# A change to a kernel

A Trainium2 kernel in raw Bass. Each change is traced through the code before it is run; then its result is given, and at the end why.

## The inputs

From the reference program:

~~~python
D_MODEL = 1024
BATCH = 1
SEQ = 512
DEPTH = 2
GRID_W = 64
CTX_LEN = 256
MIX_WIDTH = D_MODEL
RET_WIDTH = MIX_WIDTH // 2
RET_HEADS = 8
RET_HEAD_DIM = RET_WIDTH // RET_HEADS
FOURIER_WIDTH = MIX_WIDTH // 4
FOURIER_GROUPS = 4
CONV_WIDTH = MIX_WIDTH // 4
CONV_GROUPS = 4
CHUNK = 128
ROPE_BASE = 10000.0
FFN_HIDDEN = ((8 * D_MODEL // 3 + 127) // 128) * 128
EPS = 1e-6
Q0 = 0
K0 = Q0 + RET_WIDTH
V0 = K0 + RET_WIDTH
G0 = V0 + RET_WIDTH
F0 = G0 + RET_WIDTH
CB0 = F0 + FOURIER_WIDTH
CC0 = CB0 + CONV_WIDTH
CH0 = CC0 + CONV_WIDTH
IN_WIDTH = CH0 + CONV_WIDTH
kernel_name = 'hybrid_retention_fourier_shortconv_dit'
_drawn_inputs = setup_inputs
def setup_inputs(seed: int = 0) -> dict:
    key = jax.random.key(seed)
    ks = jax.random.split(key, 14)
    f32 = jnp.float32
    def nrm(k, shape, scale):
        return jax.random.normal(k, shape, f32) * scale
    base = np.log(2.0 ** (5.0 + np.arange(RET_HEADS)) - 1.0).astype(np.float32)
    return {
        'x': nrm(ks[0], (BATCH, SEQ, D_MODEL), 1.0),
        'c': nrm(ks[1], (BATCH, D_MODEL), 1.0),
        'ctx': nrm(ks[2], (BATCH, CTX_LEN, D_MODEL), 1.0),
        'c_ctx': nrm(ks[3], (D_MODEL,), 1.0),
        'w_mod': nrm(ks[4], (DEPTH, D_MODEL, 6 * D_MODEL), D_MODEL ** -0.5),
        'b_mod': nrm(ks[5], (DEPTH, 6 * D_MODEL), 0.02),
        'w_in': nrm(ks[6], (DEPTH, D_MODEL, IN_WIDTH), D_MODEL ** -0.5),
        'ret_decay_logit': jnp.asarray(base) + nrm(ks[7], (DEPTH, 2, RET_HEADS), 0.1),
        'mix_conv_w': nrm(ks[8], (DEPTH, 3, CONV_WIDTH), 3 ** -0.5),
        'w_out': nrm(ks[9], (DEPTH, MIX_WIDTH, D_MODEL), MIX_WIDTH ** -0.5),
        'ffn_w_up': nrm(ks[10], (DEPTH, D_MODEL, 2 * FFN_HIDDEN), D_MODEL ** -0.5),
        'ffn_conv_w': nrm(ks[11], (DEPTH, 3, 2 * FFN_HIDDEN), 3 ** -0.5),
        'ffn_w_down': nrm(ks[12], (DEPTH, FFN_HIDDEN, D_MODEL), FFN_HIDDEN ** -0.5),
        'final_norm_g': 1.0 + nrm(ks[13], (D_MODEL,), 0.05),
    }
def setup_inputs(seed=0):
    import zlib
    import numpy as np
    out = dict(_drawn_inputs(seed))
    spreads = {}
    factors = {}
    for name, (base, spread) in spreads.items():
        noise = np.random.default_rng([zlib.crc32(name.encode()), seed]).standard_normal(out[name].shape)
        drawn = base * np.exp(spread * noise) if base else spread * noise
        out[name] = __import__('jax').numpy.asarray(drawn.astype(out[name].dtype))
    for name, factor in factors.items():
        out[name] = (out[name] * factor).astype(out[name].dtype)
    return out
~~~

## The kernel

This version passes the check below. Parts that the changes do not touch are left out, as marked.

~~~python
import concourse.bass as bass
from concourse import mybir
from concourse.alu_op_type import AluOpType as ALU
import numpy as np
P = 128
T, C = 512, 256
TC = T + C
D = 1024
KB = D // P
DEPTH = 2
H, HD = 8, 64
HB = H * HD // P
CH = 128
NLC, NCC = T // CH, C // CH
# ... lines 15 to 17 left out
NHB = HID // P
GROUPS = [8, 7, 7]
EPS = 1e-6
GRID_W = 64
# ... lines 22 to 24 left out
CG = 32
# ... lines 26 to 59 left out
NORMS = ["n2_0", "n1_1", "n2_1", "final"]
# ... lines 61 to 70 left out
def retention_plan(l):
    c0, c1 = NLC, NLC + 1
# ... lines 73 to 98 left out
def build_program(nc, io):
# ... lines 100 to 104 left out
    def new(name, shape, dt=fp32):
        t = at(name, shape, top[0], dt)
        top[0] += (int(np.prod(shape[1:])) * 4 + 31) // 32 * 32
        return t
    x = new("x", [P, KB, TC])
    h_hi = new("h_hi", [P, KB, TC], f32r)
    h_lo = new("h_lo", [P, KB, TC], f32r)
    raw = [new(f"raw{i}", [P, 8 * P]) for i in range(2)]
    w_hi = [new(f"w_hi{i}", [P, 8 * P], f32r) for i in range(2)]
    w_lo = [new(f"w_lo{i}", [P, 8 * P], f32r) for i in range(2)]
    mask = new("mask", [P, 2, 4, CH])
    xi = new("xi", [P, 2, HB, CH])
# ... lines 117 to 124 stand in the diff
    n_mod = len(MOD_ORDER)
    modv = new("modv", [P, 2, n_mod])
    mod_acc = new("mod_acc", [P, 2, 2])
    vec_w = {"bmod": n_mod, "ffnw": DEPTH * 2 * NHB * 3, "mixw": DEPTH * FB * 3, "fng": KB, "logit": DEPTH * 24}
# ... lines 129 to 132 left out
    vecs = new("vecs", [P, n])
    ld = new("ld", [P, DEPTH * 24])
    ldt = new("ldt", [P, 3, DEPTH * 24])
# ... lines 136 to 143 stand in the diff
    Y = at("Y", [P, KB, TC], work)
    kT = at("kT", [P, HB, TC], work + 24576)
    ktok = at("ktok", [P, NLC + NCC, 4 * P], work + 36864)
    vtok = at("vtok", [P, NLC + NCC, 4 * P], work + 49152)
    z = at("z", [P, FB, TC], work + 61440)
    state = {"b": at("S_b", [P, NLC, HB, P], work + 67584), "f": at("S_f", [P, 2, HB, P], work + 75776)}
    St = at("St", [P, 2, 4, CH], work + 79872)
    osq = at("osq", [P, HB, CH], work + 86016)
    vz = at("vz", [P, H, HD], work + 83968)
    qxi = at("qxi", [P, 2, HB, CH], work + 88064)
    c_b = at("c_b", [P, 2, D], work + 67584)
    mod_slot = [at(f"mod_slot{i}", [P, D], work + 75776 + 4096 * i) for i in range(2)]
    rot = [at(f"rot{i}", [P, T], work + 83968 + 2048 * i) for i in range(2)]
    eb = at("eb", [P, 2, 4, CH], work + 88064)
    G_hi = at("G_hi", [P, NLC, 4 * P], work + 24576, f32r)
    G_lo = at("G_lo", [P, NLC, 4 * P], work + 32768, f32r)
# ... lines 160 to 164 left out
    expo = at("expo", [P, 6, CH], work + 55296)
    sq = [at(f"sq{i}", [P, TC], work + 61440 + 3072 * i) for i in range(2)]
    nt = [at(f"nt{i}", [P, TC], work + 83968 + 3072 * i) for i in range(2)]
    fin = at("fin", [P, KB, T], work)
    sq_sum = at("sq_sum", [P, TC], work + 58368)
    start_slot = [at(f"start_slot{i}", [P, KB, 2 * P], work + 8192 * i) for i in range(START_SLOTS)]
# ... lines 171 to 180 stand in the diff
    sem = nc.alloc_semaphore
    def vec(name, i):
        return vecs[:, vec_at[name] + i:vec_at[name] + i + 1]
    def vec_dyn(name, i):
        return vecs[:, bass.ds(i + vec_at[name], 1)]
# ... lines 186 to 208 left out
    S = []
    for l in range(DEPTH):
# ... lines 211 to 215 left out
        S.append({n: sem(f"{n}_{l}") for n in names})
# ... lines 217 to 229 left out
    with block:
        @block.sync
        def _(sp):
            def load_slab(s, p):
                sp.dma_start(raw[p][:, :], io["slabs"][s, :, :]).then_inc(loaded[p], 16)
# ... lines 235 to 239 left out
            def load_mods(m, n):
                for j in range(m, m + n):
                    if j >= 2:
                        sp.wait_ge(mod_used, j - 1)
                    sp.dma_start(mod_slot[j % 2][:, :], io["mods"][j, :, :]).then_inc(mod_loaded[j % 2], 16)
            def load_x(j):
                sp.dma_start(x[:, 2 * j:2 * j + 2, :], io["x"][:, 2 * j:2 * j + 2, :]).then_inc(x_loaded[j], 16)
# ... lines 247 to 260 left out
            tab = io["tables"]
            for dst, src in ((rope_cos[:, :], tab[:, 0:T]), (rope_sin[:, :], tab[:, T:2 * T]),
                             (expo[:, :, :].rearrange("p a b -> p (a b)"), tab[:, 2 * T:2 * T + 6 * CH]),
                             (chan[:, :], tab[:, 1792:2048])):
                sp.dma_start(dst, src).then_inc(consts_loaded, 16)
            s, m = 2, 0
            for n_mods in MODS_KVQ:
                for p in range(2):
                    sp.wait_ge(split, 4 * (s + p - 1))
                    load_slab(s + p, p)
                    if s == 2 and p == 0:
                        for i, name in enumerate(("c", "c_ctx")):
                            sp.dma_start(c_b[:, i, :], io[name].to_broadcast([P, D])).then_inc(c_loaded, 16)
# ... lines 274 to 278 left out
            sp.wait_ge(S[0]["o_ready"], NLC + NCC)
# ... lines 280 to 317 left out
            for part, (_, a, b) in enumerate(norm_parts("final")):
                for k in range(KB):
                    sp.wait_ge(out_ready, KB * part + k + 1)
                    sp.dma_start(io["out"][k, :, a:b], fin[:, k, a:b]).then_inc(out_stored, 16)
            sp.wait_ge(out_stored, 16 * 2 * KB)
        @block.gpsimd
        def _(pool):
            nc.gpsimd.memset(eps[:, :], EPS).then_inc(fills, 1)
            nc.gpsimd.memset(ones[:, :], 1.0).then_inc(fills, 1)
            pool.wait_ge(fills, 2)
            def split_half(s, half):
                p, n = s % 2, s // 2
                a, b = (0, 4 * P) if half == 0 else (4 * P, slab_blocks(s) * P)
                if half == 0:
                    pool.wait_ge(loaded[p], 16 * (n + 1))
                if n and half == 0 and not narrow(s - 2):
# ... lines 334 to 336 left out
                nc.gpsimd.tensor_scalar(w_hi[p][:, a:b], raw[p][:, a:b], 1.0, 1.0, ALU.mult, ALU.mult).then_inc(split, 1)
                pool.wait_ge(split, 4 * s + 2 * half + 1)
                nc.gpsimd.tensor_tensor(w_lo[p][:, a:b], raw[p][:, a:b], w_hi[p][:, a:b].bitcast(fp32),
                                        ALU.subtract).then_inc(split, 1)
            for s in range(PLAN["end"]):
                for half in range(2):
                    split_half(s, half)
        @block.scalar
# ... lines 345 to 351 stand in the diff
            act.wait_ge(fills, 2)
            def decays(l):
                s, o = S[l], l * 24
# ... lines 355 to 358 left out
                for d, dst in ((0, mask), (1, eb)):
                    for hh in range(H):
                        nc.scalar.activation(dst[:, hh % 2, hh // 2, :], expo[:, 2 * d, :], ACT.Exp,
                                             scale=ld[:, o + 8 * d + hh:o + 8 * d + hh + 1]).then_inc(s["decay_exp"], 1)
                for d in range(2):
                    for b in range(HB):
                        q = o + 16 + 4 * d + b
                        nc.scalar.activation(xi[:, d, b, :], expo[:, 4 + d, :], ACT.Exp, scale=ld[:, q:q + 1])\
                            .then_inc(s["decay_exp"], 1)
                    nc.scalar.activation(zeta[:, d, :], ld[:, o + 8 * d:o + 8 * d + 8], ACT.Exp,
                                         scale=small[:, 2 + d:3 + d]).then_inc(s["decay_exp"], 1)
                nc.scalar.activation(cdec[:, :, :].rearrange("p a b -> p (a b)"), ld[:, o + 16:o + 24], ACT.Exp,
                                     scale=float(CH)).then_inc(s["decay_exp"], 1)
            def move_start_rows(b):
# ... lines 373 to 375 left out
                nc.scalar.activation(start_rows[b % 2][:, :], aux(0)[:, 0:2 * P], ACT.Copy).then_inc(start_rows_ready, 1)
            def norm(name, ncol, l, sh, x_ready):
                s = norms[name]
                for k in range(KB):
                    if k == 0:
                        nc.scalar.activation(root_probe[:, :], eps[:, :], ACT.Sqrt)
                    if k == 4:
                        move_start_rows(0)
                    x_ready(k)
                    if k >= 3:
                        act.wait_ge(s["sq_added"], k - 2)
# ... lines 387 to 394 stand in the diff
                    move_start_rows(1)
                    move_start_rows(2)
                cols = [(0, 0, T)] + ([(1, T, TC)] if ncol == TC else [])
                for k in range(KB):
                    for st, a, b in cols:
                        act.wait_ge(s["nt_ready"], len(cols) * k + st + 1)
                        nc.scalar.activation(h_hi[:, k, a:b], nt[k % 2][:, a:b], ACT.Identity,
                                             bias=mod(l, st, sh, k)).then_inc(s["hi_ready"], 1)
                    if name == "n1_0" and k + 3 < KB:
                        move_start_rows(k + 3)
            def norm_in_parts(name, first, sh, x_ready):
                s, l, at_ = norms[name], 0 if name == "n2_0" else 1, 2 * NORMS.index(name)
                (_, _, mid), (_, _, ncol) = parts = norm_parts(name)
                def square(k, a, b):
                    if k >= 3:
                        act.wait_ge(s["sq_added"], k - 2)
# ... lines 411 to 420 stand in the diff
                    nc.scalar.activation(h_hi[:, k, a:b], nt[k % 2][:, a:b], ACT.Identity, bias=mod(l, st, sh, k))\
                        .then_inc(s["hi_ready"], 1)
                for k in range(KB - 2):
                    x_ready(k)
                    if k == 0:
                        nc.scalar.activation(root_probe[:, :], eps[:, :], ACT.Sqrt)
                    square(k, 0, ncol)
                for k in (KB - 2, KB - 1):
                    act.wait_ge(part_added, at_ + k - (KB - 3))
                    square(k, 0, mid)
                act.wait_ge(*drained_by(first + KB - 2))
                square(KB - 2, mid, ncol)
# ... lines 433 to 437 left out
                square(KB - 1, mid, ncol)
# ... lines 439 to 453 left out
            for l in range(DEPTH):
# ... lines 455 to 457 left out
                if l == 0:
                    norm("n1_0", TC, 0, SH1, lambda k: act.wait_ge(x_loaded[k // 2], 16))
                    act.wait_ge(ld_ready, 1)
                    nc.scalar.activation(ldt[:, 0, :], ldt[:, 1, :], ACT.Exp, scale=-1.0).then_inc(ld_ready, 1)
                else:
                    norm_in_parts("n1_1", PLAN[0, "down", 2], SH1, x_after(PLAN[0, "down", 2], (S[0]["x2_ctx"], 2 * KB)))
                def copy_out(slab, dst, ncol):
                    p = slab % 2
                    act.wait_ge(done, slab + 1)
                    nc.scalar.activation(dst, pair[p][:, 0:ncol], ACT.Copy).then_inc(drained[p], 1)
                def swap(src, slab, unit):
# ... lines 469 to 472 left out
                    for g in range(4):
                        a, b = 32 * g, 32 * (g ^ 1)
                        act.dma_start(rot[p][a:a + 32, :], src[b:b + 32]).then_inc(rot_loaded[p], 16)
# ... lines 476 to 485 left out
                for c in range(NLC + NCC):
                    act.wait_ge(s["tr_done"], c + 1)
                    nc.scalar.activation(vtok[:, c, :], aux(2 + c % 2), ACT.Copy).then_inc(s["v_moved"], 1)
                for j in range(HB):
                    if j == HB - 1:
                        for c in range(NLC + NCC):
                            u = NLC + NCC + c
                            act.wait_ge(s["tr_done"], u + 1)
                            nc.scalar.activation(ktok[:, c, :], aux(2 + u % 2), ACT.Copy).then_inc(s["k_moved"], 1)
# ... lines 495 to 503 left out
                for step in mixer_plan(l):
# ... lines 505 to 516 left out
                    elif step[0] == "out":
                        col = step[2]
                        act.wait_ge(s["o_done"], n + 1)
                        nc.scalar.activation(Y[:, 0:HB, col:col + CH], by_block(aux(2)), ACT.Copy)\
                            .then_inc(s["o_copied"], 1)
# ... lines 522 to 528 stand in the diff
                    act.wait_ge(s["o_ready"], n)
                    for i, name in enumerate(("c", "c_ctx")):
                        act.dma_start(c_b[:, i, :], io[name].to_broadcast([P, D])).then_inc(c_loaded, 16)
                    act.dma_start(expo[:, :, :].rearrange("p a b -> p (a b)"), tab[:, 2 * T:2 * T + 6 * CH])\
# ... lines 533 to 542 left out
                for n in range(dft_slabs(l)):
                    act.wait_ge(s["G_done"], n + 1)
                    nc.scalar.activation(G_hi[:, n, :], aux(n % 2), ACT.Copy).then_inc(s["G_hi_ready"], 1)
# ... lines 546 to 557 left out
                for g, n in enumerate(GROUPS):
                    s0 = PLAN[l, "up", g]
                    def hidden(i, first):
# ... lines 561 to 567 left out
                        nc.scalar.activation(tg[:, 0:nlat], pair[1][:, 0:nlat], ACT.Copy,
                                             scale=vec_dyn("ffnw", w + 3 * NHB)).then_inc(s["tg_ready"], 1)
# ... lines 570 to 580 left out
        def _(dve):
# ... lines 582 to 603 left out
            def log_decays():
# ... lines 605 to 618 left out
                nc.vector.scalar_tensor_tensor(ld[:, :], yc, -2.0, yb, ALU.mult, ALU.add).then_inc(ld_ready, 1)
            def decays(l):
                s = S[l]
                dve.wait_ge(s["decay_exp"], 27)
                for p in range(2):
                    chain(nc.vector.tensor_tensor(mask[:, p, :, :], mask[:, p, :, :],
                                                  expo[:, 1:2, :].to_broadcast([P, 4, CH]), ALU.mult))
                    chain(nc.vector.tensor_tensor(eb[:, p, :, :], eb[:, p, :, :],
                                                  expo[:, 3:4, :].to_broadcast([P, 4, CH]), ALU.mult))
                    chain(nc.vector.tensor_tensor(mask[:, p, :, :], mask[:, p, :, :], eb[:, p, :, :], ALU.add))
                chain(nc.vector.tensor_scalar(zeta[:, :, :], zeta[:, :, :], HD ** -0.5, None, ALU.mult))
            def add_square(name, ncol, p, k):
# ... lines 631 to 634 left out
                nc.vector.tensor_tensor(sq_sum[:, 0:ncol], sq_sum[:, 0:ncol], sq[p][:, 0:ncol], ALU.add)\
                    .then_inc(s["sq_added"], 1)
            def norm(name, ncol, l, sc, sh):
                s = norms[name]
                cols = [(0, 0, T)] + ([(1, T, TC)] if ncol == TC else [])
# ... lines 640 to 647 stand in the diff
                def first_mods(b):
                    dve.wait_ge(start_turned, b + 1)
                    for kind, one in ((0, 1.0), (1, 0.0)):
                        i = kind * KB + b
                        nc.vector.scalar_tensor_tensor(
                            modv[:, :, i:i + 1], aux(1)[:, 4 * b + 2 * kind:4 * b + 2 * kind + 2].unsqueeze(2), one,
                            vecs[:, vec_at["bmod"] + i:vec_at["bmod"] + i + 1].unsqueeze(1).to_broadcast([P, 2, 1]),
                            ALU.add, ALU.add).then_inc(start_ready, 1)
                    dve.wait_ge(start_ready, 2 * b + 2)
                def scale(k):
                    if name == "n1_0":
                        first_mods(k)
                    for st, a, b in cols:
                        if k == 0:
                            dve.wait_ge(s["rbc_ready"], st + 1)
                        nc.vector.scalar_tensor_tensor(nt[k % 2][:, a:b], aux23[:, a:b], mod(l, st, sc, k),
                                                       x[:, k, a:b], ALU.mult, ALU.mult).then_inc(s["nt_ready"], 1)
                if sc is None:
                    for k in range(KB):
                        nc.vector.scalar_tensor_tensor(fin[:, k, :], aux23[:, 0:T], vec("fng", k), x[:, k, 0:T],
                                                       ALU.mult, ALU.mult).then_inc(out_ready, 1)
                    return
                scale(0)
                for k in range(KB):
                    if k + 1 < KB:
                        if k:
                            dve.wait_ge(s["h_ready"], len(cols) * k)
                        scale(k + 1)
# ... lines 676 to 680 left out
            def norm_in_parts(name, first, kind, sc, sh, mods=None, mods_in=None):
                s, at_ = norms[name], 2 * NORMS.index(name)
                lx = 0 if name in ("n2_0", "n1_1") else 1
                l = 0 if name == "n2_0" else 1
                parts = norm_parts(name)
                ncol = parts[1][2]
                def update(k, part, ins_sem):
                    st, a, b = parts[part]
                    nc.vector.scalar_tensor_tensor(x[:, k, a:b], pair[k % 2][:, a:b], mod(lx, st, kind, k), x[:, k, a:b],
                                                   ALU.mult, ALU.add).then_inc(ins_sem, 1)
                def add_part(k, part, n):
                    _, a, b = parts[part]
                    dve.wait_ge(s["sq_ready"], n)
                    dve.wait_ge(s["sq_added"], KB - 3 + part)
# ... lines 695 to 703 stand in the diff
                        dve.wait_ge(s["rbc_ready"], at_ + part + 1)
                    if k > 1:
                        dve.wait_ge(s["h_ready"], KB * part + k - 1)
                    nc.vector.scalar_tensor_tensor(nt[k % 2][:, a:b], aux(2 + part)[:, 0:b - a], mod(l, st, sc, k),
                                                   x[:, k, a:b], ALU.mult, ALU.mult).then_inc(s["nt_ready"], 1)
                def low(part, k):
                    st, a, b = parts[part]
# ... lines 711 to 714 left out
                def finish(part, k):
                    _, a, b = parts[part]
                    if k == 0:
                        dve.wait_ge(s["rbc_ready"], at_ + part + 1)
                    nc.vector.scalar_tensor_tensor(fin[:, k, a:b], aux(2 + part)[:, 0:b - a], vec("fng", k), x[:, k, a:b],
                                                   ALU.mult, ALU.mult).then_inc(out_ready, 1)
                for k in (KB - 2, KB - 1):
# ... lines 722 to 726 left out
                    dve.wait_ge(part_done, at_ + k - (KB - 3))
# ... lines 728 to 767 left out
            for l in range(DEPTH):
# ... lines 769 to 774 left out
                def rope(buf, unit):
# ... lines 776 to 779 left out
                    nc.vector.tensor_tensor(buf, buf, rot[p][:, :], ALU.add).then_inc(s["roped"], 1)
# ... lines 781 to 830 left out
                for item in mixer_plan(l):
# ... lines 832 to 848 left out
                    if item[0] == "state":
# ... lines 850 to 856 left out
                        for hh in range(2):
# ... lines 858 to 861 left out
                            else:
                                chain(nc.vector.tensor_tensor(to[r, :, r], state[prev[0]][r, prev[1], :, r],
                                                              cdec[r, d, :].unsqueeze(2).to_broadcast([HD, HB, HD]),
                                                              ALU.mult))
# ... lines 866 to 870 left out
                    q = Y[:, 0:HB, col:col + CH]
                    if name == "out" and conv_due:
                        convolution(conv_due.pop(0))
                    if name == "scores":
                        if n_chunk == 0:
                            rope(Y[:, HB - 1, 0:T], 2 * HB - 1)
                            dve.wait_ge(s["roped"], 2 * HB)
                        for d, st in ((0, fwd), (1, bwd)):
                            nc.vector.tensor_tensor(qxi[:, d, :, :], q, xi[:, d, :, :], ALU.mult)\
                                .then_inc(s["qxi_ready"], 1)
                        dve.wait_ge(s["scores_done"], n_chunk + 1)
                        for p in range(2):
                            nc.vector.tensor_tensor(St[:, p, :, :], by_block(aux(p)), mask[:, p, :, :], ALU.mult)\
# ... lines 884 to 894 stand in the diff
                    dve.wait_ge(*drained_by(PLAN[l, "g"] + j))
                    nc.vector.tensor_tensor(Y[:, j, 0:nlat], Y[:, j, 0:nlat], sg[j % 2][:, 0:nlat], ALU.mult)\
                        .then_inc(s["y_ready"], 1)
# ... lines 898 to 904 left out
                for n in range(dft_slabs(l)):
                    dve.wait_ge(s["G_hi_ready"], n + 1)
                    nc.vector.tensor_tensor(G_lo[:, n, :], aux(n % 2), G_hi[:, n, :].bitcast(fp32),
# ... lines 908 to 915 left out
                for b in range(FB):
                    nc.vector.scalar_tensor_tensor(
                        Y[:, 4 + b, 0:T].rearrange("p (t s) -> p t s", s=2),
                        small[:, 4:6].unsqueeze(1).to_broadcast([P, T // 2, 2]), mid[:, b:b + 1],
                        aux(2 + b).rearrange("p (t s) -> p t s", s=2), ALU.mult, ALU.add).then_inc(s["four_ready"], 1)
                if l == 0:
                    dve.wait_ge(done, PLAN[l, "dft"] + NLF + NCC)
# ... lines 923 to 927 left out
                def residual(first, kind, ctx_ready, ctx_before=0, mods=None, name=None, counts=None):
                    start, per = steps[0], 0 if mods is None else 4
                    c0 = mod_col(l, kind)
# ... lines 931 to 1033 left out
        def _(pe):
# ... lines 1035 to 1088 left out
            def turn_mods(b):
# ... lines 1090 to 1092 left out
                for kind in range(2):
                    ins = nc.tensor.matmul(aux(1)[:, 4 * b + 2 * kind:4 * b + 2 * kind + 2],
                                           start_rows[b % 2][:, kind * P:kind * P + P], small[:, 6:8], start=True, stop=True)
# ... lines 1096 to 1099 left out
                    for p in range(2):
                        slab(p, 2 * i + (first + p), i + uses, *rest)
            def sum_squares(name, ncol):
                s = norms[name]
# ... lines 1104 to 1111 stand in the diff
                _, a, b = norm_parts(name)[part]
                opens = n == 0 and (part == 0 or a == T)
                if part == 0 and n == 4:
                    pe.wait_ge(split, 4 * s + 4)
# ... lines 1116 to 1118 left out
                w = slice(n * P, n * P + P)
                for j, (wt, xt) in enumerate(((w_hi, hi), (w_lo, hi), (w_hi, lo))):
                    if j == 2 and lo_ready is not None:
                        pe.wait_ge(*lo_ready)
                    ins = nc.tensor.matmul(pair[p][:, a:b], wt[p][:, w], xt[:, k, a:b], start=opens and j == 0,
                                           stop=n == len(order) - 1 and j == 2, skip_group_check=True)
# ... lines 1125 to 1129 left out
                return ins
            def part_sums(name, part):
                s = norms[name]
                _, a, b = norm_parts(name)[part]
# ... lines 1134 to 1151 stand in the diff
                slabs(first + 2, KB // 2 - 2, *rest)
                s0, at_ = first + KB - 2, 2 * NORMS.index(name)
                one = (order, hi, lo, name)
                for p in range(2):
# ... lines 1156 to 1159 left out
                for p in range(2):
                    pe.wait_ge(part_added, at_ + p + 1)
# ... lines 1162 to 1172 left out
            def pair_behind_norm(first, name):
# ... lines 1174 to 1177 left out
                for part, lag in ((0, 3), (1, 1)):
                    for p, k in in_turns(KB, lag):
# ... lines 1180 to 1182 left out
                        if part == 0 and (p, k) == (0, 2):
                            part_sums(name, 1)
                        if part == 0 and (p, k) == (0, 5):
# ... lines 1186 to 1197 stand in the diff
                s = S[l]
                both, lat = [(0, T), (T, TC)], [(0, T)]
                cols = both if l == 0 else lat
# ... lines 1201 to 1232 left out
                for j in range(HB):
# ... lines 1234 to 1240 left out
                    for k in range(KB):
# ... lines 1242 to 1244 left out
                        if n >= 2:
# ... lines 1246 to 1248 left out
                            else:
                                pe.wait_ge(s["k_moved"], last - (NLC + NCC) + 1)
                        src = Y if j == 1 else kT
# ... lines 1252 to 1256 left out
                pe.wait_ge(s["k_moved"], NLC + NCC)
                n_state = n_chunk = 0
                def misc_free():
                    if n_state:
                        pe.wait_ge(s["state_ready"], 2 * n_state)
                    if n_chunk:
                        pe.wait_ge(s["o_ready"], n_chunk)
                for item in mixer_plan(l):
# ... lines 1265 to 1271 left out
                    if item[0] == "state":
# ... lines 1273 to 1276 left out
                        for b in range(HB):
                            for hh in range(2):
                                lo = b * P + HD * hh
                                ins = nc.tensor.matmul(aux(3)[HD * hh:HD * hh + HD, lo:lo + HD],
                                                       ktok[:, c, lo:lo + HD], vz[:, 2 * b + hh, :],
# ... lines 1282 to 1285 left out
                    if name == "scores":
                        if n_chunk == 0:
                            pe.wait_ge(s["roped"], 2 * HB)
                            if l == 0:
# ... lines 1290 to 1295 stand in the diff
                                ins = nc.tensor.matmul(aux(hh)[:, b * CH:b * CH + CH], kT[r, b, col:col + CH],
                                                       Y[r, b, col:col + CH], start=True, stop=True)
                        ins.then_inc(s["scores_done"], 1)
                    elif name == "out":
                        pe.wait_ge(s["qxi_ready"], 2 * (n_chunk + 1))
                        pe.wait_ge(s["state_ready"], 2 * n_state)
                        pe.wait_ge(s["St_ready"], 2 * (n_chunk + 1))
                        if n_chunk:
                            pe.wait_ge(s["osq_ready"], n_chunk)
                        begun = False
                        for d, st in ((0, fwd), (1, bwd)):
                            if st is None:
                                continue
                            for b in range(HB):
                                nc.tensor.matmul(aux(2)[:, b * CH:b * CH + CH], state[st[0]][:, st[1], b, :],
                                                 qxi[:, d, b, :], start=not begun, stop=True, skip_group_check=begun)
                                begun = True
                        for b in range(HB):
                            for hh in range(2):
                                r = slice(HD * hh, HD * hh + HD)
                                ins = nc.tensor.matmul(aux(2)[r, b * CH:b * CH + CH],
                                                       vtok[:, c, (2 * b + hh) * HD:(2 * b + hh + 1) * HD],
                                                       St[:, hh, b, :], start=False, stop=True, skip_group_check=True)
                        ins.then_inc(s["o_done"], 1)
                    elif name == "sums":
# ... lines 1321 to 1336 stand in the diff
                def channels(n):
                    if n >= 2:
                        pe.wait_ge(s["G_split"], n - 1)
                    bank = aux(n % 2)
# ... lines 1341 to 1352 left out
                pe.wait_ge(s["St_ready"], 2 * n_chunk)
                pe.wait_ge(s["o_ready"], n_chunk)
                nd = dft_slabs(l)
                channels(0)
                for n in range(nd):
# ... lines 1358 to 1369 left out
                    for t in range(2):
                        if t and n < NLF:
                            pe.wait_ge(split, 4 * sl + 4)
                        for b in range(FB):
                            g = slice((2 * b + t) * P, (2 * b + t + 1) * P)
                            for k, (G, W) in enumerate(((G_hi, w_hi), (G_lo, w_hi), (G_hi, w_lo))):
# ... lines 1376 to 1379 left out
                                else:
                                    ins = nc.tensor.matmul(aux(0)[:, b * w:(b + 1) * w], G[:, n, g],
                                                           W[p][:, t * w:(t + 1) * w],
                                                           start=first and b == 0 and t == 0 and k == 0, stop=True,
                                                           skip_group_check=True)
# ... lines 1385 to 1404 left out
def tables():
    i = np.arange(CH)
    diff = i[None, :] - i[:, None]
    parts = []
    rows = T // GRID_W
    n_freq = HD // 4
    freq = ROPE_BASE ** (-np.arange(n_freq, dtype=np.float64) / n_freq)
    row, colm = np.repeat(np.arange(rows), GRID_W), np.tile(np.arange(GRID_W), rows)
    ang = np.concatenate([row[:, None] * freq, colm[:, None] * freq], axis=-1).T
    parts.append(np.tile(np.cos(ang), (4, 1)))
    parts.append(np.tile(np.concatenate([-np.sin(ang), np.sin(ang)]), (2, 1)))
    scale = HD ** -0.5
    parts += [np.maximum(diff, 0), (diff >= 0) * scale, np.maximum(-diff, 0), (diff <= 0) * scale]
    parts += [np.tile(i + 1, (P, 1)), np.tile(CH - i, (P, 1))]
    c = np.arange(FG)
    phi = 2 * np.pi * np.outer(c, c) / FG
    for f in (np.cos, np.sin):
        parts.append(np.kron(np.eye(2), f(phi)) / np.sqrt(FG))
# ... lines 1423 to 1429 stand in the diff
    th = 2 * np.pi * (np.outer(t, t) % n) / n
    both = np.concatenate([np.cos(th), -np.sin(th)], axis=1) / np.sqrt(n)
    out = np.zeros((n // P, P, 8 * P), np.float32)
    out[:, :, :2 * n] = both.reshape(n // P, P, 2 * n)
    return out
def tiles(w, row_blocks):
    cols = w.shape[1] // P
    a = w.reshape(row_blocks, P, cols, P).transpose(2, 1, 0, 3).reshape(cols, P, row_blocks * P)
    if row_blocks < 8:
        a = np.concatenate([a, np.zeros((cols, P, (8 - row_blocks) * P), a.dtype)], axis=2)
    return a
def kernel(x, c, ctx, c_ctx, w_mod, b_mod, w_in, ret_decay_logit, mix_conv_w, w_out, ffn_w_up, ffn_conv_w,
# ... lines 1442 to 1479 left out
    vecs = np.concatenate([bmod, ffnw, mixw, fng] + logit, axis=1)
# ... lines 1481 to 1489 left out
    io = {k[3:]: nc.dram_tensor(k, v.shape, mybir.dt.from_np(v.dtype), kind="ExternalInput").ap()
          for k, v in arrays.items()}
    io["out"] = nc.dram_tensor("out", (KB, P, T), mybir.dt.float32, kind="ExternalOutput").ap()
# ... lines 1493 to 1496 left out
~~~

## The check

Each version is built for the chip and then run in the instruction-level simulator with its race detector on. The run must end, and the outputs must be finite and agree with the reference within bounds. A version can fail by a data race, a semaphore race, a deadlock, NaN or inf, wrong values, a read of memory that it has not written, or a refusal by the build. The simulator fills memory that was never written with NaN and refuses most reads of bytes that still belong to an earlier tile. The race detector takes semaphore waits and drains, with what follows from them, as order. Queue order serves between TensorE's matmuls and transposes, except in the row-tile case below; on another engine it does not order a compute instruction's write after an earlier compute instruction's read, whatever the distance. It also counts as data races, when nothing orders them, two engines on one PSUM bank and 32-partition quadrant, reads included; two matmuls from different row tiles of one tiling mode into one bank and quadrant; and two Pool instructions in which different Q7 cores both read or both write the same 16 partitions, the cores being counted from each operand's start partition. A wait on an engine's compute instruction covers its earlier compute instructions. Most reads of SBUF or PSUM bytes last written under another tensor's name are refused, padding included.

## Change 1, to the kernel above

~~~diff
--- before.py
+++ after.py
@@ -117,8 +117,9 @@
     rope_cos = new("rope_cos", [P, T])
     rope_sin = new("rope_sin", [P, T])
     chan = new("chan", [P, 2 * P])
-    ident_small = new("ident_small", [P, P + 8])
-    ident, small = ident_small[:, 0:P], ident_small[:, P:P + 8]
+    ident_small = new("ident_small", [P, P + 172])
+    ident, small = ident_small[:, 0:P], ident_small[:, P:P + 12]
+    head_sum, head_row = ident_small[:, P + 12:P + 12 + CG], ident_small[:, P + 44:P + 172]
     eps = new("eps", [P, 1])
     ones = new("ones", [P, 1])
     root_probe = new("root_probe", [P, 1])
@@ -136,8 +137,7 @@
     zeta = new("zeta", [P, 2, H])
     cdec = new("cdec", [P, 2, HB])
     mid = new("mid", [P, FB])
-    rs = new("rs", [P, 8])
-    rinv = new("rinv", [P, 8])
+    roots = new("roots", [P, 2, CH])
     ct = new("ct", [P, TC])
     work = top[0]
     assert work + 92160 <= nc.sbuf_usable_end, (work + 92160, nc.sbuf_usable_end)
@@ -171,10 +171,11 @@
     start_rows = [at(f"start_rows{i}", [P, 2 * P], work + 49152 + 1024 * i) for i in range(2)]
     c_cols = at("c_cols", [P, KB, CG], work + 51200)
     pair = [nc.alloc_psum_tensor(f"pair{i}", [P, 1024], fp32) for i in range(2)]
-    aux01 = nc.alloc_psum_tensor("aux01", [P, 1024], fp32)
-    aux23 = nc.alloc_psum_tensor("aux23", [P, 1024], fp32)
+    aux_all = nc.alloc_psum_tensor("aux", [P, 2048], fp32)
+    aux01, aux23 = aux_all[:, 0:1024], aux_all[:, 1024:2048]
+    one_of_each = aux_all[:, :].rearrange("p (b i) -> p b i", b=4)[:, :, 0:CH]
     def aux(i):
-        return (aux01 if i < 2 else aux23)[:, (i % 2) * 512:(i % 2) * 512 + 512]
+        return aux_all[:, i * 512:i * 512 + 512]
     middle = pair[0][:, 1022:1024]
     def by_block(bank):
         return bank.rearrange("p (b i) -> p b i", b=HB)
@@ -345,7 +346,7 @@
         def _(act):
             tab = io["tables"]
             act.dma_start(c_cols[:, :, :], io["c_cols"]).then_inc(c_cols_loaded, 16)
-            for dst, src in ((vecs[:, :], io["vecs"]), (ident_small[:, :], tab[:, 2048:2048 + P + 8])):
+            for dst, src in ((vecs[:, :], io["vecs"]), (ident_small[:, :], tab[:, 2048:2048 + P + 172])):
                 act.dma_start(dst, src).then_inc(first_loaded, 16)
             act.wait_ge(c_cols_loaded, 16)
             nc.scalar.activation(c_cols[:, :, :], c_cols[:, :, :], ACT.Silu).then_inc(c_ready, 1)
@@ -387,8 +388,9 @@
                     nc.scalar.activation((sq[k % 2] if k else sq_sum)[:, 0:ncol], x[:, k, 0:ncol], ACT.Square)\
                         .then_inc(s["sq_ready"], 1)
                 act.wait_ge(s["sums_done"], 1)
-                nc.scalar.activation(rs[:, 0:ncol // P], aux(2)[:, 0:ncol // P], ACT.Sqrt, bias=eps[:, 0:1],
-                                     scale=1.0 / D).then_inc(s["rs_ready"], 1)
+                for part, r in enumerate((slice(0, NLC * CG), slice(0, NCC * CG))):
+                    nc.scalar.activation(roots[r, part, :], aux(2)[r, part * P:part * P + P], ACT.Sqrt,
+                                         bias=eps[r, 0:1], scale=1.0 / D).then_inc(s["rs_ready"], 1)
                 if sh is None:
                     return
                 if name == "n1_0":
@@ -411,10 +413,10 @@
                     nc.scalar.activation((sq[k % 2] if k else sq_sum)[:, a:b], x[:, k, a:b], ACT.Square)\
                         .then_inc(s["sq_ready"], 1)
                 def root(part):
-                    c0, c1 = parts[part][1] // P, parts[part][2] // P
+                    r = slice(0, (parts[part][2] - parts[part][1]) // P * CG)
                     act.wait_ge(s["sums_done"], at_ + part + 1)
-                    nc.scalar.activation(rs[:, c0:c1], aux(3)[:, c0:c1], ACT.Sqrt, bias=eps[:, 0:1], scale=1.0 / D)\
-                        .then_inc(s["rs_ready"], 1)
+                    nc.scalar.activation(roots[r, part, :], aux(3)[r, part * P:part * P + P], ACT.Sqrt,
+                                         bias=eps[r, 0:1], scale=1.0 / D).then_inc(s["rs_ready"], 1)
                 def high(part, k):
                     st, a, b = parts[part]
                     act.wait_ge(s["nt_ready"], KB * part + k + 1)
@@ -522,7 +524,7 @@
                         nc.scalar.activation(osq[:, :, :], by_block(aux(2)), ACT.Square).then_inc(s["osq_ready"], 1)
                     elif step[0] == "sums":
                         act.wait_ge(s["hsum_done"], n + 1)
-                        nc.scalar.activation(rs[:, 0:H], aux(3)[:, 0:H], ACT.Sqrt, bias=eps[:, 0:1], scale=1.0 / HD)\
+                        nc.scalar.activation(roots[:, 0, :], aux(3)[:, 0:CH], ACT.Sqrt, bias=eps[:, 0:1], scale=1.0 / HD)\
                             .then_inc(s["hrs_ready"], 1)
                         n += 1
                 if l == 0:
@@ -640,8 +642,9 @@
                 if name == "n1_0":
                     for k in range(1, KB - 1):
                         add_square(name, ncol, k % 2, k)
-                dve.wait_ge(s["rs_ready"], 1)
-                nc.vector.reciprocal(rinv[:, 0:ncol // P], rs[:, 0:ncol // P]).then_inc(s["rinv_ready"], 1)
+                for part, r in enumerate((slice(0, NLC * CG), slice(0, NCC * CG))):
+                    dve.wait_ge(s["rs_ready"], part + 1)
+                    nc.vector.reciprocal(roots[r, part, :], roots[r, part, :]).then_inc(s["rinv_ready"], 1)
                 dve.wait_ge(s["rbc_ready"], 1)
                 if name == "n1_0":
                     dve.wait_ge(first_loaded, 16 * 2)
@@ -695,9 +698,9 @@
                     nc.vector.tensor_tensor(sq_sum[:, a:b], sq_sum[:, a:b], sq[k % 2][:, a:b], ALU.add)\
                         .then_inc(s["sq_added"], 1)
                 def invert(part):
-                    c0, c1 = parts[part][1] // P, parts[part][2] // P
+                    r = slice(0, (parts[part][2] - parts[part][1]) // P * CG)
                     dve.wait_ge(s["rs_ready"], at_ + part + 1)
-                    nc.vector.reciprocal(rinv[:, c0:c1], rs[:, c0:c1]).then_inc(s["rinv_ready"], 1)
+                    nc.vector.reciprocal(roots[r, part, :], roots[r, part, :]).then_inc(s["rinv_ready"], 1)
                 def scale(part, k):
                     st, a, b = parts[part]
                     if k == 0:
@@ -884,11 +887,11 @@
                                 .then_inc(s["St_ready"], 1)
                     elif name == "sums":
                         dve.wait_ge(s["hrs_ready"], n_chunk + 1)
-                        nc.vector.reciprocal(rinv[:, 0:H], rs[:, 0:H]).then_inc(s["hrinv_ready"], 1)
+                        nc.vector.reciprocal(roots[:, 1, :], roots[:, 0, :]).then_inc(s["hrinv_ready"], 1)
                     elif name == "roots":
                         dve.wait_ge(s["hbc_done"], n_chunk + 1)
                         dve.wait_ge(s["o_copied"], n_chunk + 1)
-                        nc.vector.tensor_tensor(q, by_block(aux(3)), q, ALU.mult).then_inc(s["o_ready"], 1)
+                        nc.vector.tensor_tensor(q, one_of_each, q, ALU.mult).then_inc(s["o_ready"], 1)
                         n_chunk += 1
                 dve.wait_ge(s["o_ready"], n_chunk)
                 def gated(j):
@@ -1104,8 +1107,10 @@
                 for part, (buf, wait) in enumerate(((sq_sum, (s["sq_added"], KB - 2)), (sq[1], (s["sq_ready"], KB)))):
                     pe.wait_ge(*wait)
                     for c in range(ncol // P):
-                        ins = nc.tensor.matmul(aux(2)[:, c:c + 1], buf[:, c * P:c * P + P], ones[:, 0:1],
-                                               start=part == 0 and c == 0, stop=True, skip_group_check=True)
+                        g, at_ = c % 4 * CG, c // 4 * P
+                        ins = nc.tensor.matmul(aux(2)[g:g + CG, at_:at_ + P], ones[:, 0:1].to_broadcast([P, CG]),
+                                               buf[:, c * P:c * P + P], start=part == 0 and c < 4, stop=part == 1,
+                                               skip_group_check=True)
                 ins.then_inc(s["sums_done"], 1)
             def part_tile(p, s, n, order, hi, lo, name, part, ready):
                 k = order[n]
@@ -1134,18 +1139,22 @@
                 for i, (buf, wait) in enumerate(((sq_sum, (s["sq_added"], KB - 2 + part)),
                                                  (sq[1], (s["sq_ready"], KB + 2 * part)))):
                     pe.wait_ge(*wait)
-                    for c in range(a // P, b // P):
-                        ins = nc.tensor.matmul(aux(3)[:, c:c + 1], buf[:, c * P:c * P + P], ones[:, 0:1],
-                                               start=part == 0 and i == 0 and c == 0, stop=True, skip_group_check=True)
+                    for g in range((b - a) // P):
+                        ins = nc.tensor.matmul(aux(3)[g * CG:g * CG + CG, part * P:part * P + P],
+                                               ones[:, 0:1].to_broadcast([P, CG]),
+                                               buf[:, a + g * P:a + g * P + P], start=i == 0, stop=i == 1)
                 ins.then_inc(s["sums_done"], 1)
+            def spread(out, part, groups):
+                r = slice(0, groups * CG)
+                for g in range(groups):
+                    ins = nc.tensor.matmul(out[:, g * P:g * P + P], small[r, 8 + g:9 + g].to_broadcast([groups * CG, P]),
+                                           roots[r, part, :], start=True, stop=True)
+                return ins
             def part_roots(name, part):
                 s = norms[name]
                 _, a, b = norm_parts(name)[part]
                 pe.wait_ge(s["rinv_ready"], 2 * NORMS.index(name) + part + 1)
-                for c in range(a // P, b // P):
-                    ins = nc.tensor.matmul(aux(2 + part)[:, c * P - a:c * P - a + P],
-                                           rinv[:, c:c + 1].to_broadcast([P, P]), ident[:, :], start=True, stop=True)
-                ins.then_inc(s["rbc_ready"], 1)
+                spread(aux(2 + part), part, (b - a) // P).then_inc(s["rbc_ready"], 1)
             def slabs_into_norm(first, order, hi, lo, cols, ready, name, free):
                 rest = (order, hi, lo, cols, ready)
                 first_pair(first, *rest, last_late(len(order), 5 if name in NORMS[:2] else 4))
@@ -1186,12 +1195,9 @@
                             part_roots(name, 1)
             def spread_roots(name, ncol):
                 s = norms[name]
-                pe.wait_ge(s["rinv_ready"], 1)
-                for c in range(ncol // P):
-                    ins = nc.tensor.matmul(aux23[:, c * P:c * P + P], rinv[:, c:c + 1].to_broadcast([P, P]),
-                                           ident[:, :], start=True, stop=True)
-                    if c in (NLC - 1, NLC + NCC - 1):
-                        ins.then_inc(s["rbc_ready"], 1)
+                for part, n in enumerate((NLC, NCC)):
+                    pe.wait_ge(s["rinv_ready"], part + 1)
+                    spread(aux(2 + part), part, n).then_inc(s["rbc_ready"], 1)
             pe.wait_ge(fills, 2)
             all_k = list(range(KB))
             for l in range(DEPTH):
@@ -1290,6 +1296,7 @@
                                 pe.wait_ge(mod_used, sum(MODS_KVQ))
                         else:
                             pe.wait_ge(s["St_ready"], 2 * n_chunk)
+                            pe.wait_ge(s["o_ready"], n_chunk)
                         for b in range(HB):
                             for hh in range(2):
                                 r = slice(HD * hh, HD * hh + HD)
@@ -1321,16 +1328,14 @@
                         misc_free()
                         pe.wait_ge(s["osq_ready"], n_chunk + 1)
                         for b in range(HB):
-                            ins = nc.tensor.matmul(aux(3)[:, 2 * b:2 * b + 2], osq[:, b, :], small[:, 0:2],
+                            ins = nc.tensor.matmul(aux(3)[b * CG:b * CG + CG, 0:CH], head_sum, osq[:, b, :],
                                                    start=True, stop=True)
                         ins.then_inc(s["hsum_done"], 1)
                     else:
                         pe.wait_ge(s["hrinv_ready"], n_chunk + 1)
                         for b in range(HB):
-                            for hh in range(2):
-                                ins = nc.tensor.matmul(aux(3)[HD * hh:HD * hh + HD, b * CH:b * CH + CH],
-                                                       rinv[:, 2 * b + hh:2 * b + hh + 1].to_broadcast([P, HD]),
-                                                       ident[:, :], start=True, stop=True)
+                            g = slice(b * CG, b * CG + CG)
+                            ins = nc.tensor.matmul(aux(b)[:, 0:CH], head_row[g], roots[g, 1, :], start=True, stop=True)
                         ins.then_inc(s["hbc_done"], 1)
                         n_chunk += 1
                 pe.wait_ge(consts_loaded, 16 * 4)
@@ -1423,7 +1428,11 @@
     parts.append(np.eye(P))
     parts.append(np.stack([np.arange(P) < HD, np.arange(P) >= HD, CH - 1 - np.arange(P), np.arange(P),
                            np.full(P, T ** -0.5), np.full(P, -T ** -0.5),
-                           np.arange(P) % CG == 0, np.arange(P) % CG == 1], axis=1))
+                           np.arange(P) % CG == 0, np.arange(P) % CG == 1]
+                          + [np.arange(P) == CG * g for g in range(4)], axis=1))
+    row, half = np.arange(P)[:, None], np.arange(P)[None, :] // HD
+    parts.append(row // HD == np.arange(CG)[None, :] // (CG // 2))
+    parts.append((row % CG == half * (CG // 2)))
     return np.concatenate(parts, axis=1).astype(np.float32)
 def token_tables(n):
     t = np.arange(n)
~~~

### Trace

1. Hunks in order.
 - `ident_small` grows to P+172: `small` has 12 columns, `head_sum` 32, `head_row` 128.
 - `rs` and `rinv` give way to `roots` [P,2,128].
 - PSUM `aux01` and `aux23` become views of `aux_all`; `one_of_each` takes columns 0:128 of the four aux banks.
 - The table load is widened.
 - ACT `norm`: two Sqrt into `roots[r, part]`, from aux(2), with `rs_ready` +2.
 - ACT `root(part)`: reads aux(3) columns part*128.
 - ACT mixer "sums": Sqrt of aux(3)[:,0:128].
 - DVE `norm`: two reciprocals in place, `rinv_ready` +2. `invert` is changed likewise.
 - DVE mixer: reciprocal from roots 0 to roots 1; "roots" multiplies by `one_of_each`.
 - PE `sum_squares` writes four quadrants of aux(2); `part_sums` writes quadrants of aux(3); `spread` is new and is used by `part_roots` and `spread_roots`.
 - PE scores gains a wait on `o_ready`; "sums" and "roots" are rewritten; `tables()` gets new columns.

2. Table widths: 128 + 12 + 32 + 128 = 300 = P+172, and the load takes 300 columns from 2048. `head_sum` is 12..44 after P and `head_row` 44..172, in the order of the appends. Booleans stacked with floats become float. All bytes are written by one DMA under `ident_small`. Closed.

3. SBUF bytes: x and h 73728; raw 8192; w_hi and w_lo 16384; mask and xi 8192; rope 4096; chan 1024; ident_small 1216; eps, ones and root_probe 96. That gives 112928. With n_mod taken as 96 and FB as 2: modv 768, mod_acc 32, vecs 428*4 padded to 1728, ld and ldt 768, zeta, cdec and mid 128, roots 1024, ct 3072, giving 120448. Adding 92160 gives 212608. The Trainium skill gives about 208 KiB usable, so about 200 bytes remain if `top[0]` starts at 0. That start is left out, so this is a narrow fit with a small remaining doubt.

4. `sum_squares`, ncol 768, c = 0..5. c=0..3 write quadrants 0..3, columns 0:128, with start=True. c=4 writes aux(2)[0:32,128:256] and c=5 writes [32:64,128:256], both with start=False. Do they add to stale data? The skill's PSUM page says a first matmul clears the bits of the whole bank for its quadrants, so c=0 and c=1 cleared them and c=4 and c=5 overwrite. Pass 1 has start=False everywhere and accumulates. Values are right.

5. `spread` values: column 8+g is 1 at row 32g, so out[m,i] = roots[32g,i]. In `spread_roots`, part 0 has K=128 and four groups; part 1 has K=64 and two groups. Only written rows of `roots` are read. A later start=True clears bits, not data. Closed.

6. Ordering in `norm` for n1_0. ACT issues
 A0: Sqrt reads aux(2)[0:128, 0:128], `rs_ready` becomes 1.
 A1: Sqrt reads aux(2)[0:64, 128:256], `rs_ready` becomes 2.
 DVE waits `rs_ready` 1, inverts roots[:,0], `rinv_ready` becomes 1. It then waits `rs_ready` 2, inverts part 1, `rinv_ready` becomes 2.
 PE in `spread_roots`, part 0: `pe.wait_ge(s["rinv_ready"], part + 1)` waits for 1, then `spread(aux(2 + part), part, n)` writes aux(2)[:,0:512] in four matmuls; g=1 writes columns 128:256.
 Is A1 before that write? `rinv_ready` 1 follows `rs_ready` 1, which covers A0 and ACT work before it. A1 comes after A0. Nothing in this chain covers A1.

7. Does another wait cover A1? `rinv_ready` 2 is waited for only before part 1, after the four matmuls into aux(2) have been issued. ACT's next increment after A1 that PE could see is `start_rows_ready` from `move_start_rows(1)`. The call site of `spread_roots` and the body of `turn_mods` are left out. DVE's `scale(0)` runs `first_mods(0)` after `rbc_ready` 1 and needs only `turn_mods(0)`, whose rows ACT moved at k == 4. So no printed line needs a turn of rows 1 before the spread. The previous single Sqrt and single `rinv_ready` 1 covered the whole read of aux(2); the split removed that cover. PE may write bank aux(2) while ACT reads it in quadrants 0 and 1, and it may overwrite columns 128:256 before A1 reads them. The skill's PSUM page makes two engines on one bank and quadrant at once a collision.

8. `norm_in_parts`: part 0 sums sit in aux(3) columns 0:128 and part 1 in 128:256. `part_roots` part 0 goes to aux(2), so it does not touch the bank of a pending `root(1)`. Part 1's spread into aux(3) waits for a `rinv_ready` count that follows `root(1)`. Part 1's start clears only bits, and part 0's group is already complete. Whether the waits in `part_sums` order part 1's sums after ACT's `root(0)` read depends on the place of `root(0)` among the squares. That place is left out, so this stays unjudged.

9. Mixer "sums": four outputs [32,128] in separate quadrants of aux(3), each start=True. Rows 0..15 of a quadrant hold the sum of head half 0, rows 16..31 that of half 1. "roots": `head_row[g]` picks row 0 of the quadrant for outputs below 64 and row 16 for the rest, K=32. Four different row tiles go to four different banks, aux(b), so the row-tile rule is kept.

10. Who still reads aux(0..2) then? St reads of aux(0) and aux(1) are covered, as "out" waited `St_ready` 2*(n_chunk+1). ACT's Copy and Square of aux(2) come before its Sqrt, which `hrinv_ready` covers. The next scores write aux(0) after the added `o_ready` n_chunk, which also covers DVE's read of `one_of_each` before the next "out". `channels(0)` follows `o_ready` too. The multiply has one PSUM input. Closed.

11. Reuse of `roots`: the next chunk's Sqrt into half 0 follows `hsum_done`, whose matmuls followed `misc_free` with `o_ready`. The reciprocal into half 1 follows the previous `hbc_done`. Closed.

12. Weighing: first met is step 6, in the very first norm. The PE writes of aux(2) are unordered against ACT's second Sqrt on every printed path, and a detector that goes by waits would report it. What could save the version is an unseen PE wait on later ACT work before `spread_roots`. Space is a lesser risk, and wrong values are not expected. The forecast is a data race on the aux(2) bank.

Verdict before the run: it fails with a data race (chance of passing: 27 in 100).

### Result

The version failed with a data race.

~~~text
PsumBankConflict: PSUM bank conflict (core 0): PE WRITE(aux) and the earlier Activation READ(aux) both use PSUM bank 6, partitions 0-31, and nothing orders them: the earlier instruction is Activation instruction #16 and engine PE is only synchronized with Activation instructions through #15.
Prior Instruction I-2580 : ACT Activation out=[dt.float32@roots_75_set+128:[[256, 64], [1, 128]]] in=[dt.float32@aux_set+1152:[[2048, 64], [1, 128]], dt.float32@eps_64_set:[[1, 64], [1, 1]], 0.0009765625, 0] func=ActivationFunctionType.Sqrt  update:S[rs_ready_n1_0]++1
Current Instruction I-5902 :  PE Matmult wait:S[rinv_ready_n1_0]>=1 out=[dt.float32@aux_set+1024:[[2048, 128], [1, 128]]] in=[dt.float32@roots_75_set:[[256, 128], [1, 128]], dt.float32@ident_small_63_set+136:[[300, 128], [0, 128]]] start_tensor_calc=True stop_tensor_calc=True tile_size=(128, 128) tile_position=(0, 0) 
~~~

## Trying a fix

Steps 6 and 7 found this fault: I-2580, Activation #16, is step 6's A1, reading from aux+1152. I-5902 is part 0's matmul with g=0 at aux+1024, sharing its bank behind `rinv_ready_n1_0` >= 1. Both inversions must precede the first spread.

~~~diff
--- before.py
+++ after.py
@@ -1196,6 +1196,6 @@
             def spread_roots(name, ncol):
                 s = norms[name]
+                pe.wait_ge(s["rinv_ready"], 2)
                 for part, n in enumerate((NLC, NCC)):
-                    pe.wait_ge(s["rinv_ready"], part + 1)
                     spread(aux(2 + part), part, n).then_inc(s["rbc_ready"], 1)
             pe.wait_ge(fills, 2)
~~~

Count 2 follows DVE's wait for `rs_ready` 2, so it covers both Sqrt reads of aux(2). DVE issues both reciprocals before waiting for `rbc_ready`, so no cycle arises. No space is added. What remains is a fault in `norm_in_parts` or the mixer that this one hid, above all around left-out call sites: `root(0)` against part 1's sums, and the new bank uses. That risk is moderate. Chance of passing: 76 in 100.

The patched version passed the check.

The run confirms that PE's wait for `rinv_ready` 2 orders the part 1 Sqrt before the spread; it was not run on a chip. The patch cures the fault and keeps every part of the change. It gives up part 0's matmuls overlapping part 1's inversion. "Both inversions must precede the first spread" is too strong: the part 1 Sqrt read must, and `rs_ready` 2 beside `rinv_ready` 1 would order it. `norm_in_parts` needs no such mend, since its part 0 spread goes to aux(2) and its sums are in aux(3).

## Why change 1 failed

The rule that decides the case is that two engines may use one PSUM bank and 32-partition quadrant only in order, whatever the columns. It is in the check's text and in the Trainium skill's PSUM page, which makes an overlap a hardware error with wrong reads, so a chip is exposed. Before the change, one Sqrt, `aux(2)[:, 0:ncol // P]`, read all the sums, so the first count of `rinv_ready` stood for the whole read.

The trace in hindsight. The forecast was right. Step 6 decided it, with step 7 ruling out the other printed waits. Steps 7 and 8 left points open on omitted lines: the call site of `spread_roots` and the body of `turn_mods`, and the place of `root(0)` among the squares. The message settles the first, since no wait of PE reaches the second Sqrt. The space doubt in step 3 is settled by the build, which produced a program. The patched version leaves `norm_in_parts` and the mixer as change 1 made them, so the simulator finds no fault there; that says nothing of a chip.

To carry over. When one read of a PSUM bank is split into parts with a counted increment each, check that the first write back into that bank is ordered after every part's read in the quadrants that it touches, even where the columns differ. A wait on the first part's count does not cover the later reads.
